# A change to a kernel

A Trainium2 kernel in Tile for eight cores. Each change is traced through the code before it is run; then its result is given, and at the end why.

## The inputs

From the reference program:

~~~python
D_MODEL = 2048
BATCH = 1
SEQ = 256
DEPTH = 1
HEAD_DIM = 128
DIL_GROUPS = ((128, 1), (512, 4), (2048, 16))
HEADS_PER_DIL_GROUP = 4
N_HEADS_A = HEADS_PER_DIL_GROUP * len(DIL_GROUPS)
N_HEADS_B = 4
WIDTH_A = N_HEADS_A * HEAD_DIM
WIDTH_B = N_HEADS_B * HEAD_DIM
A_OUT = HEADS_PER_DIL_GROUP * HEAD_DIM
D_IN = 3 * WIDTH_A + 3 * WIDTH_B + 2 * D_MODEL
D_FF = 5632
CONV_WIDTH = 3
PLE_DIM = 256
BLOCK = 128
RMS_EPS = 1e-6
ALIBI_MAX = 8.0
kernel_name = 'hybrid_dilated_stickbreak_convffn'
_drawn_inputs = setup_float32
def setup_float32(seed: int = 0) -> dict:
    key = jax.random.key(0)
    ks = jax.random.split(key, 20)
    f32 = jnp.float32
    def nrm(k, shape, scale):
        return jax.random.normal(k, shape, f32) * scale
    def gain(k):
        return 1.0 + 0.05 * jax.random.normal(k, (DEPTH, D_MODEL), f32)
    return {
        'x': nrm(ks[0], (BATCH, SEQ, D_MODEL), 1.0),
        'p': nrm(ks[1], (DEPTH, BATCH, SEQ, PLE_DIM), 1.0),
        'g_mix_pre': gain(ks[2]),
        'w_in': nrm(ks[3], (DEPTH, D_MODEL, D_IN), D_MODEL ** -0.5),
        'w_branch_a': nrm(ks[4], (DEPTH, A_OUT, D_MODEL), A_OUT ** -0.5),
        'w_branch_b': nrm(ks[5], (DEPTH, WIDTH_B, D_MODEL), WIDTH_B ** -0.5),
        'w_out': nrm(ks[6], (DEPTH, D_MODEL, D_MODEL), D_MODEL ** -0.5),
        'g_mix_post': gain(ks[7]),
        'g_ffn_pre': gain(ks[8]),
        'w_up': nrm(ks[9], (DEPTH, D_MODEL, 2 * D_FF), D_MODEL ** -0.5),
        'conv_w': nrm(ks[10], (DEPTH, CONV_WIDTH, 2 * D_FF), CONV_WIDTH ** -0.5),
        'conv_b': nrm(ks[11], (DEPTH, 2 * D_FF), 0.01),
        'w_down': nrm(ks[12], (DEPTH, D_FF, D_MODEL), D_FF ** -0.5),
        'g_ffn_post': gain(ks[13]),
        'w_ple_in': nrm(ks[14], (DEPTH, PLE_DIM, D_MODEL), PLE_DIM ** -0.5),
        'w_ple_gate': nrm(ks[15], (DEPTH, D_MODEL, D_MODEL), D_MODEL ** -0.5),
    }
def setup_float32(seed=0):
    import zlib
    import numpy as np
    out = dict(_drawn_inputs(seed))
    spreads = {}
    factors = {'conv_b': 7.201}
    for name, (base, spread) in spreads.items():
        noise = np.random.default_rng([zlib.crc32(name.encode()), seed]).standard_normal(out[name].shape)
        drawn = base * np.exp(spread * noise) if base else spread * noise
        out[name] = __import__('jax').numpy.asarray(drawn.astype(out[name].dtype))
    for name, factor in factors.items():
        out[name] = (out[name] * factor).astype(out[name].dtype)
    return out
def setup_inputs():
    return {k: jnp.asarray(v).astype(jnp.bfloat16) for k, v in setup_float32(0).items()}
~~~

## The kernel

This version passes the check below. Lines that stand in the diff are not repeated here, as marked.

~~~python
import numpy as np
from concourse import mybir, bass
from concourse.libnrt import PhysicalAddress, get_dma_mask_from_physical, logical_to_physical_core_id
ACT = mybir.ActivationFunctionType
OP = mybir.AluOpType
BF = mybir.dt.bfloat16
F32 = mybir.dt.float32
I32 = mybir.dt.int32
AX = mybir.AxisListType
GROUP = [list(range(8))]
P = 128
S = 256
D = 2048
KT = D // P
FF = 5632
FFC = FF // 8
NFT = 6
EPS = 1e-6
SCALE = 128 ** -0.5
ALL8 = ("core_a", "core_b", "hbm")
def input_shard_spec():
    return {
        "w_branch_a": (None, None, ALL8),
        "w_branch_b": (None, None, ALL8),
        "w_out": (None, None, ALL8),
        "w_down": (None, None, ALL8),
        "w_ple_in": (None, None, ALL8),
        "w_ple_gate": (None, None, ALL8),
        "g_mix_post": (None, ALL8),
        "g_ffn_post": (None, ALL8),
    }
def _targets(arm):
    me = arm.logical % 8
    slot = int(arm) // 128
    res = []
    for r in range(8):
        ph = logical_to_physical_core_id(arm.logical - me + r, slot, trn_type="TRN2")
        res.append((PhysicalAddress.from_phys(ph), get_dma_mask_from_physical(arm.pa.phys, ph)))
    return me, res
def kernel(tc, ins, outs):
    nc = tc.nc
    x = ins["x"][0]
    out = outs[0][0]
    heads = np.arange(12)
    slopes = 2.0 ** (-8.0 * (heads + 1) / 12.0)
    tab = np.zeros((8, P, 8), np.float32)
    for r in range(8):
        role, jj = r % 4, r // 4
        j = 2 * jj + (role if role < 2 else 0)
        for g in range(3):
            tab[r, :, g] = -slopes[4 * g + j]
        tab[r, :, 3] = 1.0 if role < 2 else 0.0
        tab[r, :, 4] = 0.0 if role < 2 else 1.0
    tab_dram = nc.inline_tensor(tab, name="rank_table")
    from contextlib import ExitStack
    with ExitStack() as es:
        sb = es.enter_context(tc.sbuf_pool(name="sb", bufs=1))
        ps = es.enter_context(tc.psum_pool(name="ps", bufs=1))
# ... lines 59 to 64 stand in the diff
            nc.sync.dma_start(out=xtm[b], in_=x[b * P:(b + 1) * P, :])
        gst = tile([16, P], BF, "gst")
        nc.scalar.dma_start(out=gst[:], in_=ins["g_mix_pre"][0].rearrange("(t p) -> t p", p=P))
# ... lines 68 to 133 stand in the diff
        nc.gpsimd.affine_select(out=identf[:], in_=identf[:], compare_op=OP.is_equal, fill=0.0, base=0,
                                pattern=[[-1, P]], channel_multiplier=1)
        nc.vector.tensor_copy(ident[:], identf[:])
        onesf = tile([P, P], F32, "onesf")
        nc.vector.memset(onesf[:], 1.0)
        zz = tile([P, 256], F32, "zz")
        nc.gpsimd.memset(zz[:], 0.0)
# ... lines 141 to 167 stand in the diff
        nc.tensor.transpose(gps[:], gst[:], ident[0:16, 0:16])
        gmp = tile([P, 16], F32, "gmp")
        nc.vector.tensor_copy(gmp[:], gps[:])
# ... lines 171 to 185 stand in the diff
        def rsqrt_mean(src, name):
            ms = tile([P, 1], F32, name + "_ms")
            nc.vector.tensor_scalar(ms[:], src, 1.0 / D, EPS, OP.mult, OP.add)
            r = tile([P, 1], F32, name)
            nc.gpsimd.tensor_tensor(r[:], ms[:], nh[:], OP.pow)
            return r
        R0p = psum([P, S], F32, "R0p", "st", 1)
        for b in range(2):
            r = rsqrt_mean(ssx[:, b:b + 1], f"r0_{b}")
            dg = tile([P, P], F32, f"dg0_{b}", "dg", 2)
            nc.vector.tensor_scalar(dg[:], identf[:], r[:], None, OP.mult)
            nc.tensor.matmul(R0p[:, b * P:(b + 1) * P], lhsT=onesf[:], rhs=dg[:], start=True, stop=True)
        R0 = tile([P, S], F32, "R0")
        nc.scalar.activation(R0[:], R0p[:], ACT.Copy)
        own = [tile([P, 2, S], BF, f"own{u}") for u in range(3)]
        R0b = R0[:].unsqueeze(1).to_broadcast([P, 2, S])
        for u in range(3):
            acc = psum([P, 2, S], F32, f"qacc{u}", "acc", 3)
            for h in range(2):
                for k in range(KT):
                    nc.tensor.matmul(acc[:, h, :], lhsT=wq[u][:, k, h * P:(h + 1) * P], rhs=xg[:, k, :],
                                     start=(k == 0), stop=(k == KT - 1))
            nc.vector.tensor_tensor(own[u][:], acc[:], R0b, OP.mult)
        with tc.collective(replica_groups=GROUP, shared_outs=[qkv[:]], sems=1, stream="q") as cc:
            (sem,) = cc.sems
            for arm in tc.SwitchCoreId([mybir.EngineType.Pool], n=512):
                me, tg = _targets(arm)
                role, b0 = me % 4, me - me % 4
                for u in range(3):
                    for h in range(2):
                        if role < 3:
                            dst, to = qkv[:, role, u, :], b0 + h
                        else:
                            dst, to = qkv[:, u, 0, :], b0 + 3 - h
                        pa, mask = tg[to]
                        cc.remote_dma(dst, own[u][:, h, :], remote_sem=sem, pid=pa.pnc, routing_id=pa.rid,
                                      dma_engine_mask=mask)
                inc = 0
                for r in range(b0, b0 + 4):
                    src_slot = r
                    for u in range(3):
                        for h in range(2):
                            to = b0 + h if r % 4 < 3 else b0 + 3 - h
                            if to == me:
# ... lines 230 to 254 stand in the diff
            sp = psum([P, 3, 256], F32, f"sp{n}", "s", 1)
            for g in range(3):
                nc.tensor.matmul(sp[:, g, 0:kl], lhsT=qkv[:, 0, g, qs], rhs=qkv[:, 1, g, 0:kl], start=True, stop=True)
            sc = tile([P, 3, kl], F32, f"sc{n}", ("Z0", "J")[n])
            nc.vector.scalar_tensor_tensor(sc[:], sp[:, :, 0:kl], SCALE, bias[:, :, off:off + kl], OP.mult, OP.add)
            th = tile([P, kl], F32, f"th{n}", f"Z{1 + 7 * n}")
            nc.scalar.activation(th[:], sp[:, 0, 0:kl], ACT.Tanh, scale=SCALE * 0.5)
            nm = tile([P, 1], F32, f"nm{n}")
            nc.vector.tensor_reduce(nm[:], sc[:].rearrange("p g k -> p (g k)"), AX.X, OP.max, negate=True)
            pr = tile([P, 3, kl], BF, f"pr{n}", f"Z{6 + 7 * n}")
            l = tile([P, 1], F32, f"l{n}")
            nc.scalar.activation(pr[:].rearrange("p g k -> p (g k)"), sc[:].rearrange("p g k -> p (g k)"), ACT.Exp,
                                 bias=nm[:], accum_out=l[:])
            sg = tile([P, kl], F32, f"sg{n}", f"Z{2 + 7 * n}")
            nc.vector.scalar_tensor_tensor(sg[:], th[:], 1.0, bmh[:, off:off + kl], OP.add, OP.mult)
            sn = tile([P, kl], F32, f"sn{n}", f"Z{3 + 7 * n}")
            nc.vector.tensor_scalar(sn[:], sg[:], -1.0, 1.0, OP.mult, OP.add)
            cp = tile([P, kl + 1], F32, f"cp{n}", f"Z{4 + 7 * n}")
            nc.gpsimd.memset(cp[:, kl:kl + 1], 1.0)
            nc.vector.tensor_tensor_scan(cp[:, 0:kl][:, ::-1], sn[:, ::-1], zz[:, 0:kl], 1.0, OP.mult, OP.add)
            wb = tile([P, kl], F32, f"wb{n}", f"Z{5 + 7 * n}")
            nc.vector.scalar_tensor_tensor(wb[:], sg[:], rt[:, 4:5], cp[:, 1:kl + 1], OP.mult, OP.mult)
            rl = tile([P, 1], F32, f"rl{n}")
            nc.vector.reciprocal(rl[:], l[:])
            nc.vector.tensor_scalar(rl[:], rl[:], rt[:, 3:4], None, OP.mult)
            nc.vector.scalar_tensor_tensor(pr[:, 0, :], pr[:, 0, :], rl[:], wb[:], OP.mult, OP.add)
            nc.vector.tensor_scalar(pr[:, 1:3, :], pr[:, 1:3, :], rl[:], None, OP.mult)
            nb = n + 1
            pp = psum([P, 3 * nb, P], BF, f"pp{n}", "tr", 2)
            pt = tile([P, 3 * nb, P], BF, f"pt{n}", f"Z{7 + 7 * n}")
            for g in range(3):
                for b in range(nb):
                    nc.tensor.transpose(pp[:, g * nb + b, :], pr[:, g, b * P:(b + 1) * P], ident[:])
            nc.scalar.activation(pt[:], pp[:], ACT.Copy)
            yp = psum([P, P], F32, f"yp{n}", "acc", 3)
            for g in range(3):
                for b in range(nb):
                    nc.tensor.matmul(yp[:], lhsT=vt[:, g, b, :], rhs=pt[:, g * nb + b, :],
                                     start=(g == 0 and b == 0), stop=(g == 2 and b == nb - 1))
            yo = tile([P, P], BF, f"yo{n}")
            nc.vector.tensor_copy(yo[:], yp[:])
            ya = tile([P, 8, P], BF, f"yall{n}")
            with tc.collective(replica_groups=GROUP, shared_outs=[ya[:]], sems=1, stream=n) as cc:
# ... lines 298 to 308 stand in the diff
                for t in range(2):
                    for h in range(4):
                        nc.tensor.matmul(bp[:, ab, t, :], lhsT=wbr[:, ab, h, t * P:(t + 1) * P], rhs=yall[n][:, slots[h], :],
                                         start=(h == 0), stop=(h == 3))
            gy = tile([P, 2, 2, P], F32, f"gy{n}")
            nc.vector.tensor_tensor(gy[:], bp[:], gates[:, :, :, qs], OP.mult)
            mo = tile([P, 2, P], BF, f"mo{n}")
            nc.vector.tensor_tensor(mo[:], gy[:, 0], gy[:, 1], OP.add)
            mall = tile([P, 8, 2, P], BF, f"mall{n}", f"M{n}")
            with tc.collective(replica_groups=GROUP, shared_outs=[mall[:]], sems=1, stream=n) as cc:
                (sem,) = cc.sems
                inc = cc.remote_dma_broadcast_einops(mall[:], mo[:], remote_sem=sem, repeat="R p t f -> S p R t f")
                cc.wait_inc(sem, inc, acquire=[mall[:]])
            mp = psum([P, 256], F32, f"mp{n}", "acc", 3)
            for k in range(KT):
                nc.tensor.matmul(mp[:], lhsT=mall[:, k // 2, k % 2, :], rhs=wo[:, k, :], start=(k == 0), stop=(k == KT - 1))
            pay = tile([P, 132], F32, f"pay{n}")
            stf = pay[:, 128:132]
            payb = pay[:, 0:128].bitcast(BF)
            yt = tile([P, 256], BF, f"ytm{n}")
            nc.vector.tensor_tensor(yt[:], mp[:], gb[:, 0, :], OP.mult)
            jk = tile([P, 256], BF, f"jka{n}", "jk", 2)
            nc.scalar.activation(jk[:], mp[:], ACT.Square, accum_out=stf[:, 0:1])
            jk = tile([P, 256], BF, f"jkb{n}", "jk", 2)
            nc.scalar.activation(jk[:], yt[:], ACT.Square, accum_out=stf[:, 1:2])
            jk = tile([P, 256], BF, f"jkc{n}", "jk", 2)
            nc.vector.scalar_tensor_tensor(jk[:], yt[:], 2.0, xo[:, n, :], OP.mult, OP.mult, accum_out=stf[:, 2:3])
            nc.vector.memset(stf[:, 3:4], 0.0)
            tp = psum([P, 2, P], BF, f"ytp{n}", "tr", 2)
            for t in range(2):
                nc.tensor.transpose(tp[:, t, :], yt[:, t * P:(t + 1) * P], ident[:])
            nc.scalar.activation(payb, tp[:].rearrange("p t f -> p (t f)"), ACT.Copy)
            yg = tile([P, 8, 132], F32, f"yg{n}", f"M{n}")
            with tc.collective(replica_groups=GROUP, shared_outs=[yg[:]], sems=1, stream=n) as cc:
                (sem,) = cc.sems
                inc = cc.remote_dma_broadcast_einops(yg[:], pay[:], remote_sem=sem, repeat="R p f -> S p R f")
                cc.wait_inc(sem, inc, acquire=[yg[:]])
            st = tile([P, 4], F32, f"st{n}")
            nc.vector.tensor_reduce(st[:], yg[:, :, 128:132].rearrange("p r s -> p s r"), AX.X, OP.add)
            r1 = rsqrt_mean(st[:, 0:1], f"r1_{n}")
            dg = tile([P, P], F32, f"dg1_{n}", "dg", 2)
            nc.vector.tensor_scalar(dg[:], identf[:], r1[:], None, OP.mult)
            Rp = psum([P, 2, P], F32, f"R1p{n}", "st", 1)
            nc.tensor.matmul(Rp[:, 0, :], lhsT=onesf[:], rhs=dg[:], start=True, stop=True)
            R1 = tile([P, P], BF, f"R1_{n}")
            nc.vector.tensor_copy(R1[:], Rp[:, 0, :])
            ht = tile([P, KT, P], BF, f"h1_{n}")
            yv = yg[:, :, 0:128].bitcast(BF).rearrange("p r (t f) -> p r t f", t=2)
            for q in range(4):
                ks = slice(q * 4, q * 4 + 4)
                nc.vector.tensor_tensor(ht[:, ks, :].rearrange("p (r t) f -> p r t f", t=2), yv[:, q * 2:q * 2 + 2],
                                        R1[:].unsqueeze(1).unsqueeze(1).to_broadcast([P, 2, 2, P]), OP.mult)
                nc.vector.tensor_tensor(ht[:, ks, :], ht[:, ks, :], xT[:, ks, qs], OP.add)
            sh = tile([P, 1], F32, f"sh{n}")
            nc.vector.tensor_scalar(sh[:], st[:, 1:2], r1[:], st[:, 2:3], OP.mult, OP.add)
            nc.vector.tensor_scalar(sh[:], sh[:], r1[:], ssx[:, n:n + 1], OP.mult, OP.add)
            r2 = rsqrt_mean(sh[:], f"r2_{n}")
            dg = tile([P, P], F32, f"dg2_{n}", "dg", 2)
            nc.vector.tensor_scalar(dg[:], identf[:], r2[:], None, OP.mult)
            Rp2 = psum([P, 2, P], F32, f"R2p{n}", "st", 1)
# ... lines 369 to 396 stand in the diff
            if kind == "g":
# ... lines 398 to 451 stand in the diff
            for a in range(2):
                nc.tensor.transpose(ptp[:, a, b * P:(b + 1) * P], ptm[:, b, a * P:(a + 1) * P], ident[:])
        nc.scalar.activation(pT[:], ptp[:], ACT.Copy)
        eh = tile([P, 2, 256], F32, "eh", "gy0")
        ag = tile([P, 2, 256], F32, "ag", "gates")
        ho1 = tile([P, 2, 256], F32, "ho1", "gy1")
        for n in range(2):
            qs = slice(n * P, (n + 1) * P)
            ep = psum([P, 256], F32, f"ep{n}", "acc", 3)
            for a in range(2):
                nc.tensor.matmul(ep[:], lhsT=pT[:, a, qs], rhs=wpi[:, a, :], start=(a == 0), stop=(a == 1))
            nc.scalar.activation(eh[:, n, :], ep[:], ACT.Copy, scale=0.5)
            ap_ = psum([P, 256], F32, f"apl{n}", "acc", 3)
            for k in range(KT):
                nc.tensor.matmul(ap_[:], lhsT=h1[n][:, k, :], rhs=wpg[:, k, :], start=(k == 0), stop=(k == KT - 1))
            nc.scalar.activation(ag[:, n, :], ap_[:], ACT.Copy)
# ... lines 468 to 484 stand in the diff
            ft = tile([P, 256], BF, f"ft{n}", f"ft{n}")
            nc.vector.tensor_tensor(ft[:], fp[:], gb[:, 1, :], OP.mult)
            jk = tile([P, 256], BF, f"jkd{n}", "jk", 2)
            nc.scalar.activation(jk[:], fp[:], ACT.Square, accum_out=stf)
            tp = psum([P, 2, P], BF, f"ftp{n}", "tr", 2)
            for t in range(2):
                nc.tensor.transpose(tp[:, t, :], ft[:, t * P:(t + 1) * P], ident[:])
            nc.scalar.activation(payb, tp[:].rearrange("p t f -> p (t f)"), ACT.Copy)
            fg = tile([P, 8, 129], F32, f"fg{n}", f"M{n}")
            with tc.collective(replica_groups=GROUP, shared_outs=[fg[:]], sems=1, stream=n) as cc:
                (sem,) = cc.sems
                inc = cc.remote_dma_broadcast_einops(fg[:], pay[:], remote_sem=sem, repeat="R p f -> S p R f")
                cc.wait_inc(sem, inc, acquire=[fg[:]])
            s3 = tile([P, 1], F32, f"s3_{n}")
            nc.vector.tensor_reduce(s3[:], fg[:, :, 128:129].rearrange("p r s -> p s r"), AX.X, OP.add)
            r3 = rsqrt_mean(s3[:], f"r3_{n}")
            bs = tile([P, 256], F32, f"bs{n}", f"own{n}")
            nc.vector.scalar_tensor_tensor(bs[:], ft[:], r3[:], ho1[:, n, :], OP.mult, OP.add)
            gp = psum([P, 256], F32, f"gp{n}", "acc", 3)
            fgb = fg[:, :, 0:128].bitcast(BF)
            for k in range(KT):
                nc.tensor.matmul(gp[:], lhsT=fgb[:, k // 2, (k % 2) * P:(k % 2 + 1) * P], rhs=wpg[:, k, :],
                                 start=(k == 0), stop=(k == KT - 1))
            z = tile([P, 256], F32, f"z{n}", "own2")
            nc.vector.scalar_tensor_tensor(z[:], gp[:], r3[:], ag[:, n, :], OP.mult, OP.add)
            nc.scalar.activation(z[:], z[:], ACT.Tanh, scale=0.5)
            nc.vector.scalar_tensor_tensor(z[:], z[:], 1.0, eh[:, n, :], OP.add, OP.mult)
            oo = tile([P, 256], BF, f"oo{n}", f"mo{n}")
            nc.vector.tensor_tensor(oo[:], z[:], bs[:], OP.add)
            oa = tile([P, 8, 256], BF, f"oa{n}", f"h1_{n}")
            with tc.collective(replica_groups=GROUP, shared_outs=[oa[:]], sems=1, stream=n) as cc:
                (sem,) = cc.sems
                inc = cc.remote_dma_broadcast_einops(oa[:], oo[:], remote_sem=sem, repeat="R p f -> S p R f")
                cc.wait_inc(sem, inc, acquire=[oa[:]])
            nc.sync.dma_start(out=out[n * P:(n + 1) * P, :], in_=oa[:].rearrange("p r f -> p (r f)"))
~~~

## The check

Each version is built for the chip and then run in the instruction-level simulator with its race detector on. The run must end, and the outputs must be finite and agree with the reference within bounds. A version can fail by a data race, a semaphore race, a deadlock, NaN or inf, wrong values, a read of memory that it has not written, or a refusal by the build. The simulator fills memory that was never written with NaN and refuses most reads of bytes that still belong to an earlier tile. Tile gives a tile its slot at its first write; tiles of one tag take their slots in the order in which the code first writes them, while other ready work may be reordered; a deadlock over slots is found when the kernel is built.

## Change 1, to the kernel above

~~~diff
--- before.py
+++ after.py
@@ -59,6 +59,14 @@
         def tile(shape, dt, name, tag=None, bufs=1):
             return sb.tile(shape, dt, name=name, tag=tag or name, bufs=bufs)
         pid = nc.sync.partition_id()
+        chain = []
+        def wload(out, in_, depth=3):
+            i = nc.sync.dma_start(out=out, in_=in_)
+            if len(chain) >= depth:
+                tc.add_manual_dep(i.ins, chain[-depth].ins.name,
+                                  mybir.DependencyInfo(mybir.DependencyClass.Sync, mybir.DependencyReason.DATA),
+                                  reason="bounded weight queue")
+            chain.append(i)
         xtm_ = tile([P, 2, D], BF, "xtm", "S3")
         xtm = [xtm_[:, b, :] for b in range(2)]
         for b in range(2):
@@ -68,66 +76,78 @@
         w_in = ins["w_in"][0].rearrange("(a p) n -> p a n", p=P)
         wq = [tile([P, KT, 256], BF, f"wq{u}", f"W{u}") for u in range(3)]
         base = (pid % 4) * 1536 + (pid // 4) * 256
-        for u in range(3):
-            for hf in range(2):
-                ks = slice(hf * 8, hf * 8 + 8)
-                nc.sync.dma_start(out=wq[u][:, ks, :], in_=w_in[:, ks, bass.ds(base + u * 512, 256)])
         rt = tile([P, 8], F32, "rt")
-        nc.sync.dma_start(out=rt[:], in_=tab_dram[bass.ds(pid, 1)].rearrange("o p f -> (o p) f"))
         vst = tile([80, P], BF, "vst")
         cw = ins["conv_w"][0]
         cb = ins["conv_b"][0]
         g0 = pid * FFC
         v0 = pid * FFC + FF
-        nc.sync.dma_start(out=vst[16:31, :].rearrange("(j t) p -> j t p", j=3) if False else vst[16:31, :],
-                          in_=cw[:, bass.ds(g0, 640)].rearrange("j (t p) -> j t p", p=P))
-        nc.sync.dma_start(out=vst[31:46, :], in_=cw[:, bass.ds(v0, 640)].rearrange("j (t p) -> j t p", p=P))
-        nc.sync.dma_start(out=vst[46:49, 0:64], in_=cw[:, bass.ds(g0 + 640, 64)])
-        nc.sync.dma_start(out=vst[46:49, 64:128], in_=cw[:, bass.ds(v0 + 640, 64)])
-        nc.sync.dma_start(out=vst[49:54, :], in_=cb[bass.ds(g0, 640)].rearrange("(t p) -> t p", p=P))
-        nc.sync.dma_start(out=vst[54:59, :], in_=cb[bass.ds(v0, 640)].rearrange("(t p) -> t p", p=P))
-        nc.sync.dma_start(out=vst[59:60, 0:64], in_=cb[bass.ds(g0 + 640, 64)].unsqueeze(0))
-        nc.sync.dma_start(out=vst[59:60, 64:128], in_=cb[bass.ds(v0 + 640, 64)].unsqueeze(0))
-        nc.sync.dma_start(out=vst[0:16, :], in_=ins["g_ffn_pre"][0].rearrange("(t p) -> t p", p=P))
+        small = [
+            (rt[:], tab_dram[bass.ds(pid, 1)].rearrange("o p f -> (o p) f")),
+            (vst[0:16, :], ins["g_ffn_pre"][0].rearrange("(t p) -> t p", p=P)),
+            (vst[16:31, :], cw[:, bass.ds(g0, 640)].rearrange("j (t p) -> j t p", p=P)),
+            (vst[31:46, :], cw[:, bass.ds(v0, 640)].rearrange("j (t p) -> j t p", p=P)),
+            (vst[46:49, 0:64], cw[:, bass.ds(g0 + 640, 64)]),
+            (vst[46:49, 64:128], cw[:, bass.ds(v0 + 640, 64)]),
+            (vst[49:54, :], cb[bass.ds(g0, 640)].rearrange("(t p) -> t p", p=P)),
+            (vst[54:59, :], cb[bass.ds(v0, 640)].rearrange("(t p) -> t p", p=P)),
+            (vst[59:60, 0:64], cb[bass.ds(g0 + 640, 64)].unsqueeze(0)),
+            (vst[59:60, 64:128], cb[bass.ds(v0 + 640, 64)].unsqueeze(0)),
+        ]
+        def smalls(n):
+            for _ in range(n):
+                if small:
+                    o, i = small.pop(0)
+                    nc.sync.dma_start(out=o, in_=i)
+        for u in range(3):
+            for hf in range(2):
+                ks = slice(hf * 8, hf * 8 + 8)
+                wload(wq[u][:, ks, :], w_in[:, ks, bass.ds(base + u * 512, 256)], depth=4)
+                if u:
+                    smalls(1)
         wg = [tile([P, KT, 256], BF, f"wg{ab}", f"S{ab}") for ab in range(2)]
-        for hf in range(2):
-            ks = slice(hf * 8, hf * 8 + 8)
-            for ab in range(2):
-                nc.sync.dma_start(out=wg[ab][:, ks, :],
-                                  in_=w_in[:, ks, bass.ds(6144 + ab * 2048 + pid * 256, 256)])
+        for ab in range(2):
+            for hf in range(2):
+                ks = slice(hf * 8, hf * 8 + 8)
+                wload(wg[ab][:, ks, :], w_in[:, ks, bass.ds(6144 + ab * 2048 + pid * 256, 256)])
+                smalls(2)
         wbr = tile([P, 2, 4, 256], BF, "wbr")
-        nc.sync.dma_start(out=wbr[:, 0], in_=ins["w_branch_a"][0].rearrange("(h p) n -> p h n", p=P))
-        nc.sync.dma_start(out=wbr[:, 1], in_=ins["w_branch_b"][0].rearrange("(h p) n -> p h n", p=P))
-        wo = tile([P, KT, 256], BF, "wo", "WO")
-        for hf in range(2):
-            ks = slice(hf * 8, hf * 8 + 8)
-            nc.sync.dma_start(out=wo[:, ks], in_=ins["w_out"][0].rearrange("(a p) n -> p a n", p=P)[:, ks])
+        wload(wbr[:, 0], ins["w_branch_a"][0].rearrange("(h p) n -> p h n", p=P))
+        wload(wbr[:, 1], ins["w_branch_b"][0].rearrange("(h p) n -> p h n", p=P))
         xo = tile([P, 2, 256], BF, "xo")
         nc.sync.dma_start(out=xo[:], in_=x.rearrange("(b p) n -> p b n", p=P)[:, :, bass.ds(pid * 256, 256)])
         gb = tile([P, 2, 256], BF, "gb")
         nc.sync.dma_start(out=gb[:, 0, :], in_=ins["g_mix_post"][0].unsqueeze(0).to_broadcast([P, 256]))
-        nc.sync.dma_start(out=gb[:, 1, :], in_=ins["g_ffn_post"][0].unsqueeze(0).to_broadcast([P, 256]))
+        wo = tile([P, KT, 256], BF, "wo", "WO")
+        for hf in range(2):
+            ks = slice(hf * 8, hf * 8 + 8)
+            wload(wo[:, ks], ins["w_out"][0].rearrange("(a p) n -> p a n", p=P)[:, ks])
+        w_up = ins["w_up"][0].rearrange("(a p) n -> p a n", p=P)
+        wua = tile([P, KT, 512], BF, "wua")
+        wub = tile([P, KT, 960], BF, "wub")
+        for q in range(2):
+            ks = slice(q * 8, q * 8 + 8)
+            wload(wua[:, ks, 0:256], w_up[:, ks, bass.ds(g0, 256)])
+            wload(wua[:, ks, 256:512], w_up[:, ks, bass.ds(v0, 256)])
+        for q in range(4):
+            ks = slice(q * 4, q * 4 + 4)
+            wload(wub[:, ks, 0:448], w_up[:, ks, bass.ds(g0 + 256, 448)])
+            wload(wub[:, ks, 512:960], w_up[:, ks, bass.ds(v0 + 256, 448)])
         ptm = tile([P, 2, 256], BF, "ptm")
         nc.sync.dma_start(out=ptm[:], in_=ins["p"][0, 0].rearrange("(b p) n -> p b n", p=P))
         wpi = tile([P, 2, 256], BF, "wpi")
         nc.sync.dma_start(out=wpi[:], in_=ins["w_ple_in"][0].rearrange("(a p) n -> p a n", p=P))
-        w_up = ins["w_up"][0].rearrange("(a p) n -> p a n", p=P)
-        UPW = FFC + 64 + FFC
-        wup = tile([P, KT, UPW], BF, "wup")
-        for q in range(8):
-            ks = slice(q * 2, q * 2 + 2)
-            nc.sync.dma_start(out=wup[:, ks, 0:FFC], in_=w_up[:, ks, bass.ds(g0, FFC)])
-            nc.sync.dma_start(out=wup[:, ks, FFC + 64:UPW], in_=w_up[:, ks, bass.ds(v0, FFC)])
+        nc.sync.dma_start(out=gb[:, 1, :], in_=ins["g_ffn_post"][0].unsqueeze(0).to_broadcast([P, 256]))
         wd_ = [tile([P, 3, NFT, 256], BF, f"wd{r}", f"W{r}") for r in range(3)]
         wd = [wd_[r // 3][:, r % 3] for r in range(8)]
         w_down = ins["w_down"][0]
         for r in range(8):
-            nc.sync.dma_start(out=wd[r][:, 0:5, :], in_=w_down[r * FFC:r * FFC + 640, :].rearrange("(t p) n -> p t n", p=P))
+            wload(wd[r][:, 0:5, :], w_down[r * FFC:r * FFC + 640, :].rearrange("(t p) n -> p t n", p=P))
             nc.sync.dma_start(out=wd[r][0:64, 5, :], in_=w_down[r * FFC + 640:(r + 1) * FFC, :])
         wpg = tile([P, KT, 256], BF, "wpg", "WO")
         for hf in range(2):
             ks = slice(hf * 8, hf * 8 + 8)
-            nc.sync.dma_start(out=wpg[:, ks], in_=ins["w_ple_gate"][0].rearrange("(a p) n -> p a n", p=P)[:, ks])
+            wload(wpg[:, ks], ins["w_ple_gate"][0].rearrange("(a p) n -> p a n", p=P)[:, ks])
         ident = tile([P, P], BF, "ident")
         identf = tile([P, P], F32, "identf")
         nc.gpsimd.memset(identf[:], 1.0)
@@ -141,27 +161,7 @@
         nh = tile([P, 1], F32, "nh")
         nc.gpsimd.memset(nh[:], -0.5)
         qkv = tile([P, 3, 3, S], BF, "qkv")
-        nc.vector.memset(qkv[:], 0.0)
-        di = tile([P, 384], I32, "di", "Z0")
-        nc.gpsimd.iota(di[:, 0:128], pattern=[[-1, 128]], base=0, channel_multiplier=1)
-        nc.gpsimd.iota(di[:, 128:384], pattern=[[-1, 256]], base=128, channel_multiplier=1)
-        df = tile([P, 384], F32, "df", "Z1")
-        nc.vector.tensor_copy(df[:], di[:])
-        bias = tile([P, 3, 384], F32, "bias")
-        bmh = tile([P, 384], F32, "bmh")
-        nc.vector.tensor_scalar(bmh[:], df[:], 0.0, 0.5, OP.is_gt, OP.mult)
-        for g in range(3):
-            pen = tile([P, 384], F32, f"pen{g}", f"Z{2 + g % 2}")
-            if g == 0:
-                nc.vector.tensor_scalar(pen[:], df[:], 128.0, -1e30, OP.is_gt, OP.mult)
-            else:
-                dm = tile([P, 384], I32, f"dm{g}", "Z4")
-                nc.vector.tensor_scalar(dm[:], di[:], 3 if g == 1 else 15, None, OP.bitwise_and)
-                nc.vector.tensor_scalar(pen[:], dm[:], 0, -1e30, OP.not_equal, OP.mult)
-            neg = tile([P, 384], F32, f"neg{g}", "Z5")
-            nc.vector.tensor_scalar(neg[:], df[:], 0.0, -1e30, OP.is_lt, OP.mult)
-            nc.vector.tensor_tensor(pen[:], pen[:], neg[:], OP.add)
-            nc.vector.scalar_tensor_tensor(bias[:, g, :], df[:], rt[:, g:g + 1], pen[:], OP.mult, OP.add)
+        nc.gpsimd.memset(qkv[:], 0.0)
         def psum(shape, dt, name, tag, bufs):
             return ps.tile(shape, dt, name=name, tag=tag, bufs=bufs)
         gps = psum([P, 16], BF, "gps", "tr", 2)
@@ -171,15 +171,21 @@
         xT = tile([P, KT, S], BF, "xT")
         xg = tile([P, KT, S], BF, "xg", "S2")
         ssx = tile([P, 2], F32, "ssx")
+        def xtrans(b, q, tag, bufs):
+            tp = psum([P, 8, P], BF, f"tp{tag}{b}{q}", tag, bufs)
+            for c in range(8):
+                k = q * 8 + c
+                nc.tensor.transpose(tp[:, c, :], xtm[b][:, k * P:(k + 1) * P], ident[:])
+            return tp, (slice(None), slice(q * 8, q * 8 + 8), slice(b * P, (b + 1) * P))
         for b in range(2):
             for q in range(2):
-                tp = psum([P, 8, P], BF, f"tp{b}{q}", "tr", 2)
-                for c in range(8):
-                    k = q * 8 + c
-                    nc.tensor.transpose(tp[:, c, :], xtm[b][:, k * P:(k + 1) * P], ident[:])
-                sl = (slice(None), slice(q * 8, q * 8 + 8), slice(b * P, (b + 1) * P))
-                nc.vector.tensor_tensor(xg[sl], tp[:], gmp[:, q * 8:q * 8 + 8].unsqueeze(2).to_broadcast([P, 8, P]), OP.mult)
-                nc.scalar.activation(xT[sl], tp[:], ACT.Copy)
+                tp, sl = xtrans(b, q, "tr" if q == 0 else "acc", 2 if q == 0 else 3)
+                if q == 0:
+                    nc.vector.tensor_tensor(xg[sl], tp[:], gmp[:, q * 8:q * 8 + 8].unsqueeze(2).to_broadcast([P, 8, P]), OP.mult)
+                else:
+                    for c in range(8):
+                        k = q * 8 + c
+                        nc.scalar.activation(xg[:, k, b * P:(b + 1) * P], tp[:, c, :], ACT.Copy, scale=gmp[:, k:k + 1])
         for b in range(2):
             junk = tile([P, D], BF, f"junk{b}", "J")
             nc.scalar.activation(junk[:], xtm[b], ACT.Square, accum_out=ssx[:, b:b + 1])
@@ -230,25 +236,34 @@
                                 ph_s = tg[r][0].phys
                                 inc += bin(get_dma_mask_from_physical(ph_s, arm.pa.phys)).count("1")
                 cc.wait_inc(sem, inc, acquire=[qkv[:]])
-        gates = tile([P, 2, 2, S], BF, "gates")
-        for ab in range(2):
-            acc = psum([P, 2, S], F32, f"gacc{ab}", "acc", 3)
-            for h in range(2):
-                for k in range(KT):
-                    nc.tensor.matmul(acc[:, h, :], lhsT=wg[ab][:, k, h * P:(h + 1) * P], rhs=xg[:, k, :],
-                                     start=(k == 0), stop=(k == KT - 1))
-            gz = tile([P, 2, S], F32, f"gz{ab}", f"gy{ab}")
-            nc.vector.tensor_tensor(gz[:], acc[:], R0b, OP.mult)
-            nc.scalar.activation(gz[:], gz[:], ACT.Tanh, scale=0.5)
-            nc.vector.tensor_scalar(gates[:, ab], gz[:], 0.5, 0.5, OP.mult, OP.add)
+        di = tile([P, 384], I32, "di", "Z0")
+        nc.gpsimd.iota(di[:, 0:128], pattern=[[-1, 128]], base=0, channel_multiplier=1)
+        nc.gpsimd.iota(di[:, 128:384], pattern=[[-1, 256]], base=128, channel_multiplier=1)
+        df = tile([P, 384], F32, "df", "Z1")
+        nc.vector.tensor_copy(df[:], di[:])
+        bias = tile([P, 3, 384], F32, "bias")
+        bmh = tile([P, 384], F32, "bmh")
+        nc.vector.tensor_scalar(bmh[:], df[:], 0.0, 0.5, OP.is_gt, OP.mult)
+        for g in range(3):
+            pen = tile([P, 384], F32, f"pen{g}", f"Z{2 + g % 2}")
+            if g == 0:
+                nc.vector.tensor_scalar(pen[:], df[:], 128.0, -1e30, OP.is_gt, OP.mult)
+            else:
+                dm = tile([P, 384], I32, f"dm{g}", "Z4")
+                nc.vector.tensor_scalar(dm[:], di[:], 3 if g == 1 else 15, None, OP.bitwise_and)
+                nc.vector.tensor_scalar(pen[:], dm[:], 0, -1e30, OP.not_equal, OP.mult)
+            neg = tile([P, 384], F32, f"neg{g}", "Z5")
+            nc.vector.tensor_scalar(neg[:], df[:], 0.0, -1e30, OP.is_lt, OP.mult)
+            nc.vector.tensor_tensor(pen[:], pen[:], neg[:], OP.add)
+            nc.vector.scalar_tensor_tensor(bias[:, g, :], df[:], rt[:, g:g + 1], pen[:], OP.mult, OP.add)
         vt = tile([P, 3, 2, P], BF, "vt")
         vps = psum([P, 6, P], BF, "vps", "tr", 2)
         for g in range(3):
             for b in range(2):
                 nc.tensor.transpose(vps[:, g * 2 + b, :], qkv[:, 2, g, b * P:(b + 1) * P], ident[:])
         nc.scalar.activation(vt[:].rearrange("p g b f -> p (g b) f"), vps[:], ACT.Copy)
-        yall = []
-        for n in range(2):
+        yall = [None, None]
+        def attend(n):
             kl = (n + 1) * P
             off = 0 if n == 0 else 128
             qs = slice(n * P, (n + 1) * P)
@@ -298,11 +313,28 @@
                 (sem,) = cc.sems
                 inc = cc.remote_dma_broadcast_einops(ya[:], yo[:], remote_sem=sem, repeat="R p f -> S p R f")
                 cc.wait_inc(sem, inc, acquire=[ya[:]])
-            yall.append(ya)
+            yall[n] = ya
+        gates = tile([P, 2, 2, S], BF, "gates")
+        def gate_units():
+            for ab in range(2):
+                acc = psum([P, 2, S], F32, f"gacc{ab}", "acc", 3)
+                for h in range(2):
+                    for k in range(KT):
+                        nc.tensor.matmul(acc[:, h, :], lhsT=wg[ab][:, k, h * P:(h + 1) * P], rhs=xg[:, k, :],
+                                         start=(k == 0), stop=(k == KT - 1))
+                gz = tile([P, 2, S], F32, f"gz{ab}", f"gy{ab}")
+                nc.vector.tensor_tensor(gz[:], acc[:], R0b, OP.mult)
+                nc.scalar.activation(gz[:], gz[:], ACT.Tanh, scale=0.5)
+                nc.vector.tensor_scalar(gates[:, ab], gz[:], 0.5, 0.5, OP.mult, OP.add)
+        def x_transposed():
+            for b in range(2):
+                for q in range(2):
+                    tp, sl = xtrans(b, q, "tr", 2)
+                    nc.scalar.activation(xT[sl], tp[:], ACT.Copy)
         aslot = (0, 1, 4, 5)
         bslot = (3, 2, 7, 6)
-        h1, R2s, y_tm, r1s = [], [], [], []
-        for n in range(2):
+        h1, R2s, y_tm, r1s = {}, {}, {}, {}
+        def mix(n):
             qs = slice(n * P, (n + 1) * P)
             bp = psum([P, 2, 2, P], F32, f"bp{n}", "acc", 3)
             for ab, slots in enumerate((aslot, bslot)):
@@ -369,28 +401,30 @@
             nc.tensor.matmul(Rp2[:, 0, :], lhsT=onesf[:], rhs=dg[:], start=True, stop=True)
             R2 = tile([P, P], F32, f"R2_{n}")
             nc.scalar.activation(R2[:], Rp2[:, 0, :], ACT.Copy)
-            h1.append(ht)
-            R2s.append(R2)
-            y_tm.append(yt)
-            r1s.append(r1)
+            h1[n] = ht
+            R2s[n] = R2
+            y_tm[n] = yt
+            r1s[n] = r1
         vps2 = psum([P, 60], BF, "vps2", "tr", 2)
         nc.tensor.transpose(vps2[:], vst[0:60, :], ident[0:60, 0:60])
         vec = tile([P, 60], F32, "vec")
         nc.vector.tensor_copy(vec[:], vps2[:])
-        for k in range(KT):
-            nc.gpsimd.tensor_copy(wup[:, k, FFC:FFC + 64], wup[:, k, UPW - 64:UPW])
-            nc.vector.tensor_scalar(wup[:, k, :], wup[:, k, :], vec[:, k:k + 1], None, OP.mult)
-        seq = [("c", 0)]
-        for t in range(5):
-            seq += [("g", t), ("v", t)]
-        def cols(kind, t):
+        def prep_a():
+            for k in range(KT):
+                nc.vector.tensor_scalar(wua[:, k, :], wua[:, k, :], vec[:, k:k + 1], None, OP.mult)
+        def prep_b():
+            for k in range(KT):
+                nc.gpsimd.tensor_copy(wub[:, k, 448:512], wub[:, k, 896:960])
+                nc.vector.tensor_scalar(wub[:, k, :], wub[:, k, :], vec[:, k:k + 1], None, OP.mult)
+        seq = [[("g", 0), ("v", 0), ("g", 1), ("v", 1)], [("g", 2), ("v", 2), ("g", 3), ("v", 3)], [("g", 4), ("v", 4), ("c", 0)]]
+        def wcol(kind, t, k):
             if kind == "c":
-                c = 640
-            elif kind == "g":
-                c = t * P
-            else:
-                c = FFC + 64 + t * P
-            return slice(c, c + P)
+                return wub[:, k, 384:512]
+            if t < 2:
+                o = t * P + (256 if kind == "v" else 0)
+                return wua[:, k, o:o + P]
+            o = (t - 2) * P + (512 if kind == "v" else 0)
+            return wub[:, k, o:o + P]
         def cidx(kind, t):
             if kind == "c":
                 return [46, 47, 48], 59
@@ -398,54 +432,72 @@
                 return [16 + j * 5 + t for j in range(3)], 49 + t
             return [31 + j * 5 + t for j in range(3)], 54 + t
         sbuf_s = {}
-        for i, kt in enumerate(seq):
-            s_ = tile([P, 2 + S], BF, f"s_{kt[0]}{kt[1]}", f"Z{i}")
-            nc.gpsimd.memset(s_[:, 0:2], 0.0)
-            sbuf_s[kt] = s_
-        hall = []
+        ho, ha = [], []
         cva = tile([P, 4, P], F32, "cva", "qkv")
         cvb = tile([P, 4, P], BF, "cvb", "bias")
         cge = tile([P, 4, P], BF, "cge", "yall0")
-        for n in range(2):
-            ho = [tile([P, 3, P], BF, f"ho{n}{pc}", f"Z{11 + n * 2 + pc}") for pc in range(2)]
-            ha = [tile([P, 8, 3, P], BF, f"ha{n}{pc}", f"S{n * 2 + pc}") for pc in range(2)]
-            nc.gpsimd.memset(ho[0][64:128, 0, :], 0.0)
+        cnt = [0]
+        def up(pc, n):
+            if n == 0:
+                ho.append(tile([P, 2, S], BF, f"ho{pc}", f"HO{pc}"))
+                ha.append(tile([P, 8, 2, S], BF, f"ha{pc}", f"S{pc}"))
+                if pc == 2:
+                    nc.gpsimd.memset(ho[pc][64:128, 1, :], 0.0)
+            o = n * P
+            acc = psum([P, 4, P], F32, f"up{pc}{n}", "acc", 3)
             pend = {}
-            for i, kt in enumerate(seq):
-                if i % 4 == 0:
-                    up = psum([P, 4, P], F32, f"up{n}{i}", "acc", 3)
+            for i, kt in enumerate(seq[pc]):
+                if n == 0:
+                    s_ = tile([P, 2 + S], BF, f"s_{kt[0]}{kt[1]}", f"Z{pc * 4 + i}")
+                    nc.gpsimd.memset(s_[:, 0:2], 0.0)
+                    sbuf_s[kt] = s_
+                s_ = sbuf_s[kt]
                 for k in range(KT):
-                    nc.tensor.matmul(up[:, i % 4, :], lhsT=wup[:, k, cols(*kt)], rhs=h1[n][:, k, :],
-                                     start=(k == 0), stop=(k == KT - 1))
-                s_ = sbuf_s[kt]
-                o = n * P
-                nc.vector.tensor_tensor(s_[:, 2 + o:2 + o + P], up[:, i % 4, :], R2s[n][:], OP.mult)
+                    nc.tensor.matmul(acc[:, i, :], lhsT=wcol(*kt, k), rhs=h1[n][:, k, :], start=(k == 0), stop=(k == KT - 1))
+                nc.vector.tensor_tensor(s_[:, 2 + o:2 + o + P], acc[:, i, :], R2s[n][:], OP.mult)
                 wi, bi = cidx(*kt)
-                a_ = cva[:, i % 4, :]
+                c4 = cnt[0] % 4
+                cnt[0] += 1
+                a_ = cva[:, c4, :]
                 nc.scalar.activation(a_, s_[:, 2 + o:2 + o + P], ACT.Identity, bias=vec[:, bi:bi + 1], scale=vec[:, wi[2]:wi[2] + 1])
                 nc.vector.scalar_tensor_tensor(a_, s_[:, 1 + o:1 + o + P], vec[:, wi[1]:wi[1] + 1], a_, OP.mult, OP.add)
                 if kt[0] == "v":
-                    b_ = cvb[:, i % 4, :]
+                    b_ = cvb[:, c4, :]
                     nc.vector.scalar_tensor_tensor(b_, s_[:, o:o + P], vec[:, wi[0]:wi[0] + 1], a_, OP.mult, OP.add)
-                    slot = kt[1] + 1
-                    nc.vector.tensor_tensor(ho[slot // 3][:, slot % 3, :], pend[kt[1]], b_, OP.mult)
+                    nc.vector.tensor_tensor(ho[pc][:, kt[1] % 2, o:o + P], pend[kt[1]], b_, OP.mult)
                 else:
                     nc.vector.scalar_tensor_tensor(a_, s_[:, o:o + P], vec[:, wi[0]:wi[0] + 1], a_, OP.mult, OP.add)
-                    ge = cge[:, i % 4, :]
+                    ge = cge[:, c4, :]
                     if kt[0] == "c":
                         nc.scalar.activation(ge[0:64, :], a_[0:64, :], ACT.Gelu_apprx_tanh)
                         vb = tile([64, P], BF, f"vb{n}", "vb", 2)
                         nc.vector.tensor_copy(vb[:], a_[64:128, :])
-                        nc.vector.tensor_tensor(ho[0][0:64, 0, :], ge[0:64, :], vb[:], OP.mult)
+                        nc.vector.tensor_tensor(ho[pc][0:64, 1, o:o + P], ge[0:64, :], vb[:], OP.mult)
                     else:
                         nc.scalar.activation(ge, a_, ACT.Gelu_apprx_tanh)
                         pend[kt[1]] = ge
-            for pc in range(2):
-                with tc.collective(replica_groups=GROUP, shared_outs=[ha[pc][:]], sems=1, stream=n) as cc:
-                    (sem,) = cc.sems
-                    inc = cc.remote_dma_broadcast_einops(ha[pc][:], ho[pc][:], remote_sem=sem, repeat="R p t f -> S p R t f")
-                    cc.wait_inc(sem, inc, acquire=[ha[pc][:]])
-            hall.append(ha)
+        def send_h(pc):
+            with tc.collective(replica_groups=GROUP, shared_outs=[ha[pc][:]], sems=1, stream="h") as cc:
+                (sem,) = cc.sems
+                inc = cc.remote_dma_broadcast_einops(ha[pc][:], ho[pc][:], remote_sem=sem, repeat="R p t f -> S p R t f")
+                cc.wait_inc(sem, inc, acquire=[ha[pc][:]])
+        attend(0)
+        gate_units()
+        mix(0)
+        attend(1)
+        x_transposed()
+        mix(1)
+        prep_a()
+        up(0, 0)
+        prep_b()
+        up(0, 1)
+        send_h(0)
+        up(1, 0)
+        up(1, 1)
+        send_h(1)
+        up(2, 0)
+        up(2, 1)
+        send_h(2)
         pT = tile([P, 2, S], BF, "pT", "bmh")
         ptp = psum([P, 2, S], BF, "ptp", "tr", 2)
         for b in range(2):
@@ -468,17 +520,11 @@
             nc.vector.scalar_tensor_tensor(ho1[:, n, :], y_tm[n][:], r1s[n][:], xo[:, n, :], OP.mult, OP.add)
         for n in range(2):
             fp = psum([P, 256], F32, f"fp{n}", "acc", 3)
-            cnt = 0
-            for pc in range(2):
-                for r in range(8):
-                    for t in range(3):
-                        slot = pc * 3 + t
-                        if slot == 0:
-                            lh, rh = hall[n][pc][0:64, r, t, :], wd[r][0:64, 5, :]
-                        else:
-                            lh, rh = hall[n][pc][:, r, t, :], wd[r][:, slot - 1, :]
-                        nc.tensor.matmul(fp[:], lhsT=lh, rhs=rh, start=(cnt == 0), stop=(cnt == 47))
-                        cnt += 1
+            for i in range(48):
+                pc, r, t = i // 16, i // 2 % 8, i % 2
+                kr = slice(0, 64) if i >= 32 and t == 1 else slice(0, P)
+                nc.tensor.matmul(fp[:], lhsT=ha[pc][kr, r, t, n * P:(n + 1) * P], rhs=wd[r][kr, pc * 2 + t, :],
+                                 start=(i == 0), stop=(i == 47))
             pay = tile([P, 129], F32, f"pf{n}", f"pay{n}")
             stf = pay[:, 128:129]
             payb = pay[:, 0:128].bitcast(BF)
~~~

### Trace

1. Hunks in order.
- `wload`: Sync dependencies on `chain[-depth]`, sync queue.
- Loads: `small` list into `rt` and `vst`; `wup` split into `wua` and `wub`; `wo` and `gb` moved.
- `qkv` memset moves to gpsimd; the bias block moves behind the q collective.
- `xtrans`: tags "tr" and "acc"; the early loop now writes `xg` only.
- `attend`, `gate_units`, `x_transposed` and `mix` become functions; the lists `h1`, `R2s`, `y_tm` and `r1s` become dicts.
- `prep_a`, `prep_b`, `wcol`, `up`, `send_h`: tags `HO0..2`, `S0..2`, `Z0..10`, stream "h", then a call list.
- Down projection: 48 matmuls over three pieces.

2. `wload`: could the added dependency make a cycle? For the fourth load at depth 4, `len(chain)` is 3, so no edge is added. The fifth points at `chain[-4]`, the first load. Every edge points at a load written earlier on the same queue, so the edges cannot close a loop among themselves. The `wd` loads wait for `wq` slots, which the qacc matmuls free; `wpg` waits for `wo`, whose last reader is in `mix(1)`. None of those readers needs a later load. Closed.

3. `smalls`: are all ten issued? u=1 and u=2 give 4 calls of one; the `wg` loop gives 4 calls of two. 4 + 8 = 12, at least 10. `rt` is first. `vst` rows 0:16, 16:31, 31:46, 46:49, 49:54, 54:59 and 59:60 cover the 60 rows that `vst[0:60, :]` reads. Closed.

4. Early `xtrans`: [P,8,P] BF is 2048 bytes, one bank, under both tags. For q=1 the scale `gmp[:, k:k + 1]` is a [P,1] F32 pointer for ScalarE, reading PSUM and writing SBUF, which is legal. `xg` gets k 0..7 from VectorE and 8..15 from ScalarE, both b, so it is full before qacc. But the old `nc.scalar.activation(xT[sl], tp[:], ACT.Copy)` is removed here. Who writes `xT` now?

5. The only printed writer left is in `x_transposed`: `nc.scalar.activation(xT[sl], tp[:], ACT.Copy)`. The calls run `attend(0)`, `gate_units()`, `mix(0)`, `attend(1)`, `x_transposed()`, `mix(1)`.
The body of `mix` still has `nc.vector.tensor_tensor(ht[:, ks, :], ht[:, ks, :], xT[:, ks, qs], OP.add)`.
For n=0, `qs` is 0:128 and q=0..3 give `ks` 0:4, 4:8, 8:12 and 12:16. Those four adds read all of `xT[:, :, 0:128]`.

6. Could anything have filled that half earlier? `xT = tile([P, KT, S], BF, "xT")` has its own tag and no memset. The early loop writes `xg[sl]` or `xg[:, k, ...]` only. No line between it and `mix(0)` names `xT`.
Could Tile move the writer forward? Dependencies follow the order in which the code is written: in `mix(0)` the access is a read with no earlier write to depend on, and the copies in `x_transposed` come after it as writes following a read. Tile also gives the slot at the first write, which comes later than this read. The read therefore precedes every write on every schedule. Finding: `mix(0)` reads never-written memory. For `mix(1)` the data would be there.

7. Space: the new tags are `HO0..2`, [P,2,256] BF, 1024 bytes each, 3072 in all; `ho` formerly sat in Z11..Z14. `wua` 16384 + `wub` 30720 equals the old `wup` 47104. `ha` is 8192, the size of S0..S2.
Sum by groups, padded to 32: S0-S3 32768, W 27648, WO 8192, wbr 4096, wua/wub 47104, xo/gb/ptm/wpi 4096, gst/rt/vst 544, constants 2336, qkv 4608, Z 18976, bias/bmh 6144, gmp/xT/ssx/J 12384, dg/R0/own 5120, gates/gy/vt 7680, yo/yall/mo 5632, M/pay 9536, ytm/jk/R1/R2/ft 4608, h1 8192, vec/vb 768, remaining columns 896 (28 tiles of 32). These come to 211328; HO makes 214400.
The Trainium skill's SBUF page gives about 208 KiB usable, 212992 bytes. The old total fits by 1664 and the new one exceeds it by 1408. This is a second, serious suspicion, but it rests on an approximate limit.

8. Moved bias block: `di` (Z0), `df` (Z1), `pen`, `dm` and `neg` are written before `attend(0)` writes `sc0` (Z0) and `th0` (Z1). `rt` is loaded, and the order within each tag stays code order. Closed. The `qkv` memset runs on gpsimd into SBUF, before the collective, and is legal there.

9. Column check: `wub` 0:448 holds gate columns 256..703. `("c", 0)` takes 384:512, that is gate 640..703 plus 448:512, copied from 896:960, which is value 640..703. The gpsimd copy for each k is written before that k's scaling, so both halves are scaled once. `("v", 4)` has o = 2*128+512 = 768, value columns 512..639. Correct.

10. `up`: `c4` follows `cnt`. Piece 2, n=1 starts at cnt 19: g4 in slot 3, v4 in slot 0, c in slot 1; `pend[4]` still points at slot 3. `s_` history for n=1 comes from n=0 in the same tile. The memset of `ho[2][64:128, 1, :]` covers the rows that the "c" product leaves out.
The four groups of one bank run one after another, each finished before the next `start`, so the clearing of bits described on the Trainium skill's PSUM page loses no partial sum.

11. Down projection: i=0 gives pc 0, r 0, t 0; i=17 gives pc 1, r 0, t 1, `wd` slot 3; i=47 gives pc 2, r 7, t 1, `wd` slot 5 with rows 0:64, the rows loaded. No unwritten `wd` byte is read.

12. Ranking: the `xT` read in `mix(0)` is certain and is met as soon as that call is handled, ahead of slot placement. The space excess would appear as a build refusal if the limit is exactly 208 KiB. The other places close. The forecast is a read of never-written memory, at the add of `xT[:, ks, qs]` in `mix(0)`.

Verdict before the run: it reads memory that it has not written, or goes out of bounds (chance of passing: 3 in 100).

### Result

The version was refused by the build.

~~~text
ValueError: Not enough space for pool "sb" with 209.375 kb per partition, max_allocated=0 in MemoryType.SB. There was 207.8740234375 kb per partition left
Pool allocated at kernel.py:67
~~~

## Trying a fix

Step 7: its 214400 bytes are the message's 209.375 kb; HO0..2's 3072 break the 207.8740234375 kb limit. Tags Z11..Z13, idle after `attend(1)`, hold 1024 bytes each. Steps 5 and 6 stand too: `x_transposed()` must precede `mix(0)`, the first reader of `xT`.

~~~diff
--- before.py
+++ after.py
@@ -440,5 +440,5 @@
         def up(pc, n):
             if n == 0:
-                ho.append(tile([P, 2, S], BF, f"ho{pc}", f"HO{pc}"))
+                ho.append(tile([P, 2, S], BF, f"ho{pc}", f"Z{11 + pc}"))
                 ha.append(tile([P, 8, 2, S], BF, f"ha{pc}", f"S{pc}"))
                 if pc == 2:
@@ -484,7 +484,7 @@
         attend(0)
         gate_units()
+        x_transposed()
         mix(0)
         attend(1)
-        x_transposed()
         mix(1)
         prep_a()
~~~

The pool falls to 211328 bytes, 206.375 kb, under the limit by about 1.5 kb. `cp1`, `wb1` and `pr1` in Z11..Z13 have their last reads in `attend(1)`, before the first write of any `ho`, and `s_` ends at Z10. `xT` is full before `mix(0)`, from `xtm`, whose tag S3 has no later tile. The remaining risk is a fault in the new load chain, the interleaved collectives or the reused tile names that the refusal hid. Chance of passing: 85 in 100.

The patched version passed the check.

The pass confirms that the patched pool fits and that the check finds no other fault; the patched version was not run on a chip. The patch cures both faults. No run tested either hunk alone. The try's "hold 1024 bytes each" is exact only for `Z12` with `wb1`: `cp1` makes `Z11` at least 1028 bytes and `pr1` makes `Z13` 1536, so each tag is large enough for a `ho` tile of 1024 bytes and none grows. It gives up the place of `x_transposed()` between `attend(1)` and `mix(1)`, although `mix(0)` needs only the b=0 half, and `ho` now waits for the last readers of `cp1`, `wb1` and `pr1`.

## Why change 1 failed

The deciding rule is in the language as the code uses it: tiles of one tag share slots sized to the largest, and a new tag adds its own. The version before kept its `ho` tiles in `Z11` to `Z14`, tags that already existed for the attention tiles.

The second fault has its own rule: of the writes to a tile such as `xT`, a read depends only on those that the calls reach before it. The early loop used to fill `xT` before `mix`.

On a chip. The build refuses this version, so no program exists and nothing reaches a chip.

The trace in hindsight. Step 12 went wrong. It put the read of `xT` first, "ahead of slot placement", with nothing to support that order. Step 7 had the sum exactly and then set it aside because the skill's figure is "about 208 KiB". That figure, 212992 bytes, is 129 above the message's 212863, so the true excess is 1537, not 1408, and the margin without the `HO` tags is 1535, not 1664. Either figure is exceeded, so the sum decided the case before the run. The check builds the version before it runs it.

The second fault, in steps 4 to 6, is supported by the printed code. How the tools would report that read was not run: the refusal came first, and the patched version mended both places at once.

To carry over. When a change gives tiles new tags in a pool that is nearly full, add up the whole pool in bytes. Let an excess rank before faults that need a built program, even when the known limit is only approximate.
